# A change to a kernel

A Trainium2 kernel in raw Bass. Each change is traced through the code before it is run; then its result is given, and at the end why.

## The inputs

From the reference program:

~~~python
D_MODEL = 1024
BATCH = 1
SEQ = 256
DEPTH = 2
CHUNK = 64
N_MIXERS = 2
DA_HEADS = 8
DA_HEAD_DIM = 64
DA_V_DIM = 2 * DA_HEAD_DIM
DA_PROJ = 3 * DA_HEADS * 2 * DA_HEAD_DIM
Q_BLOCK = 128
GLA_HEADS = 4
GLA_KEY_WIDTH = D_MODEL // 2
GLA_VAL_WIDTH = D_MODEL
GLA_DK = GLA_KEY_WIDTH // GLA_HEADS
GLA_DV = GLA_VAL_WIDTH // GLA_HEADS
GLA_PROJ = 2 * GLA_KEY_WIDTH + 2 * GLA_VAL_WIDTH
GLA_GATE_RANK = 16
GLA_TAU = 16.0
FFN_DIM = 2816
N_EXPERTS = 8
TOP_K = 2
EXPERT_DIM = 3584
EXPERT_BLOCK = 256
NORM_EPS = 1e-6
kernel_name = "hybrid_diffattn_gla_moe_adaln_encoder"
_drawn_inputs = setup_inputs
def setup_inputs(seed: int = 0) -> dict:
    key = jax.random.key(seed)
    ks = iter(jax.random.split(key, 40))
    n_a = (DEPTH + 1) // 2
    n_b = DEPTH // 2
    D = D_MODEL
    def nrm(shape, scale):
        return jax.random.normal(next(ks), shape, jnp.float32) * scale
    def gain(shape):
        return 1.0 + nrm(shape, 0.05)
    return {
        "x": nrm((BATCH, SEQ, D), 1.0),
        "c": nrm((BATCH, D), 1.0),
        "ada_w": nrm((DEPTH, D, 6 * D), D ** -0.5),
        "ada_b": nrm((DEPTH, 6 * D), 0.02),
        "norm1_g": gain((DEPTH, D)),
        "norm2_g": gain((DEPTH, D)),
        "da_w_in": nrm((n_a, D, DA_PROJ), D ** -0.5),
        "da_q_gain": gain((n_a, 2, DA_HEAD_DIM)),
        "da_k_gain": gain((n_a, 2, DA_HEAD_DIM)),
        "da_lam_q1": nrm((n_a, DA_HEAD_DIM), 0.1),
        "da_lam_k1": nrm((n_a, DA_HEAD_DIM), 0.1),
        "da_lam_q2": nrm((n_a, DA_HEAD_DIM), 0.1),
        "da_lam_k2": nrm((n_a, DA_HEAD_DIM), 0.1),
        "da_subln_g": gain((n_a, DA_V_DIM)),
        "da_w_out": nrm((n_a, DA_HEADS * DA_V_DIM, D), (DA_HEADS * DA_V_DIM) ** -0.5),
        "gla_w_in": nrm((n_b, D, GLA_PROJ), D ** -0.5),
        "gla_w_a1": nrm((n_b, D, GLA_GATE_RANK), D ** -0.5),
        "gla_w_a2": nrm((n_b, GLA_GATE_RANK, GLA_KEY_WIDTH), GLA_GATE_RANK ** -0.5),
        "gla_b_a": nrm((n_b, GLA_KEY_WIDTH), 0.1),
        "gla_out_g": gain((n_b, GLA_DV)),
        "gla_w_out": nrm((n_b, GLA_VAL_WIDTH, D), GLA_VAL_WIDTH ** -0.5),
        "ffn_w1": nrm((n_a, D, FFN_DIM), D ** -0.5),
        "ffn_w3": nrm((n_a, D, FFN_DIM), D ** -0.5),
        "ffn_w2": nrm((n_a, FFN_DIM, D), FFN_DIM ** -0.5),
        "moe_router": nrm((n_b, D, N_EXPERTS), D ** -0.5),
        "moe_w1": nrm((n_b, N_EXPERTS, D, EXPERT_DIM), D ** -0.5),
        "moe_w3": nrm((n_b, N_EXPERTS, D, EXPERT_DIM), D ** -0.5),
        "moe_w2": nrm((n_b, N_EXPERTS, EXPERT_DIM, D), EXPERT_DIM ** -0.5),
    }
def setup_inputs(seed=0):
    import zlib
    import numpy as np
    out = dict(_drawn_inputs(seed))
    spreads = {}
    factors = {'da_k_gain': 3.006, 'da_lam_q1': 6.995, 'da_lam_k1': 8.0}
    for name, (base, spread) in spreads.items():
        noise = np.random.default_rng([zlib.crc32(name.encode()), seed]).standard_normal(out[name].shape)
        drawn = base * np.exp(spread * noise) if base else spread * noise
        out[name] = __import__('jax').numpy.asarray(drawn.astype(out[name].dtype))
    for name, factor in factors.items():
        out[name] = (out[name] * factor).astype(out[name].dtype)
    return out
~~~

## The kernel

This version passes the check below. Parts that the changes do not touch are left out, as marked.

~~~python
import math
from contextlib import ExitStack
import concourse.bass as bass
from concourse import mybir
ALU = mybir.AluOpType
ACT = mybir.ActivationFunctionType
AX_X = mybir.AxisListType.X
F32 = mybir.dt.float32
F32R = mybir.dt.float32r
I32 = mybir.dt.int32
P = 128
D = 1024
S = 256
TT = S // P
# ... lines 15 to 27 left out
NE = 8
# ... lines 29 to 38 left out
SUB = 1024
PPC = SLOT // SUB
# ... lines 41 to 48 left out
CAPS = {"A": P, "B": HALF, "C": P + XT}
SPREAD_BANKS = {"A": (2, 3, 4, 5), "B": (1, 3, 5, 7), "C": (2, 3, 5, 2)}
# ... lines 51 to 68 left out
def stream_of_expert(kind):
    order = []
    for c in range(ECH):
        if kind == "C":
            order += [(what, c, part) for part in range(parts_of(c)) for what in ("w1", "w3")]
        else:
            order += [(what, c, part) for what in ("w1", "w3") for part in range(parts_of(c))]
# ... lines 76 to 78 left out
def build(nc, t):
# ... lines 80 to 94 left out
    last_slot = {kind: {(what, c): i for i, (what, c, part) in enumerate(orders[kind])} for kind in orders}
    first_slot = {kind: {(what, c): i for i, (what, c, part) in reversed(list(enumerate(orders[kind])))} for kind in orders}
# ... lines 97 to 100 left out
    LIGHT_TURN = {last_slot["B"]["w3", c] + 1: c for c in range(ECH)}
    LIGHT_PT = 6
    SPREAD_AT = 7
# ... lines 104 to 112 left out
    LEFTS = {"A": 0, "B": 2 * PER, "C": 2 * PER // 3}
    GROUPS = [(0,), (1, 2), (3, 4), (5, 6), (7,)] + [(NE + o,) for o in range(OVER)]
    group_in = {group[0] - 1: g for g, group in enumerate(GROUPS) if 0 < group[0] < NE}
    SPLITS = [m for m in range(NE + OVER) if KINDS[m] != "B"]
    rank_of = {m: r for r, m in enumerate(SPLITS)}
    gkeys = [("in1", c) for c in range(6)] + [("out1", c) for c in range(2)]
    GQ = 4 * len(gkeys)
    IN1 = [key for key in gkeys if key[0] == "in1"]
# ... lines 121 to 127 stand in the diff
    in_halves = [k for k in order[0:6] if k[0] == "in0"]
    ada_order = [k for k in order if k[0].startswith("ada") and k not in by_columns]
    ada_rank = {k: i + 1 for i, k in enumerate(ada_order)}
    ROOT = {"norm0": 0, "qk": 1, "sub": 9, "norm1": 13, "norm2": 14, "gla": 15, "norm3": 19}
    with ExitStack() as ctx:
        def sb(name, shape, dt=F32):
            return ctx.enter_context(nc.sbuf_tensor(name, shape, dt))
        def sem(name):
            return ctx.enter_context(nc.semaphore(name))
        with ExitStack() as of_mixers:
            def sb_mixer(name, shape):
                return of_mixers.enter_context(nc.sbuf_tensor(name, shape, F32))
# ... lines 140 to 147 left out
        w_hi = sb("w_hi", [P, PIECES, SUB], F32R)
        w_lo = sb("w_lo", [P, PIECES, SUB], F32R)
        with ExitStack() as of_norms:
            hg_hi = of_norms.enter_context(nc.sbuf_tensor("hg_hi", [P, KT, S], F32R))
            hg_lo = of_norms.enter_context(nc.sbuf_tensor("hg_lo", [P, KT, S], F32R))
        tokens_hi = sb("tokens_hi", [P, 1, SUB], F32R)
        beside_x = sb("beside_x", [P, 2 * SUB])
        tokens_lo = sb("tokens_lo", [P, 1, SUB], F32R)
# ... lines 156 to 161 left out
        NPAR = 8 + 16 + 16 + 96 + 5
        C0, N1, N2, AB, QG = 0, 8, 24, 40, 136
        c_act = sb("c_act", [P, KT])
# ... lines 165 to 171 stand in the diff
        rstd = sb("rstd", [P, KT, S])
        with ExitStack() as of_work:
            work = of_work.enter_context(nc.sbuf_tensor("work", [P, 2, 2048], F32))
# ... lines 175 to 191 left out
        with ExitStack() as of_trunk:
            xT = of_trunk.enter_context(nc.sbuf_tensor("xT", [P, KT, S], F32))
            sq = of_trunk.enter_context(nc.sbuf_tensor("sq", [P, KT, S], F32))
            par = of_trunk.enter_context(nc.sbuf_tensor("par", [P, NPAR], F32))
            tri = of_trunk.enter_context(nc.sbuf_tensor("tri", [P, P], F32))
# ... lines 197 to 204 left out
        psum = [ctx.enter_context(nc.psum_tensor(f"bank{i}", [P, 512], F32)) for i in range(8)]
# ... lines 206 to 213 left out
        landed_beside = [sem(f"landed_beside{i}") for i in range(len(BESIDE))]
# ... lines 215 to 280 left out
        s_gn = sem("s_gn")
        g_hi = sem("g_hi")
        g_lo = sem("g_lo")
        g_free = sem("g_free")
# ... lines 285 to 292 left out
        s_lgr = sem("s_lgr")
        s_lge = sem("s_lge")
# ... lines 295 to 325 left out
        s_eye = sem("s_eye")
# ... lines 327 to 333 left out
        s_ggx = sem("s_ggx")
        s_ggxe = sem("s_ggxe")
        s_tables = sem("s_tables")
        s_xt2 = sem("s_xt2")
# ... lines 338 to 344 stand in the diff
        s_sct_end = sem("s_sct_end")
        s_add_end = sem("s_add_end")
        s_out_end = sem("s_out_end")
        s_chain = sem("s_chain")
        s_achain = sem("s_achain")
        s_gchain = sem("s_gchain")
        dist_i = sq[:, 0, :].bitcast(I32)
        slot_i = sq[:, 1, :].bitcast(I32)
        row_a, row_b = sq[:, 2, 0:P], sq[:, 3, 0:P]
# ... lines 354 to 360 stand in the diff
        wa2 = work[0:GLA_RANK, 1, 1536:2048]
        x_rows = work[:, :, 0:D]
        def att(h):
            w = work[:, h % 2, :]
# ... lines 365 to 369 left out
        la = work[:, 0, 0:1024].rearrange("p (t c) -> p t c", t=TT)
        lz = work[:, 1, 0:1024].rearrange("p (t c) -> p t c", t=TT)
        le = work[:, 1, 1024:2048].rearrange("p (t c) -> p t c", t=TT)
        a1T = work[0:GLA_RANK, 0, 1024:1280]
# ... lines 374 to 379 left out
        kdt = work[:, 0, 0:1024].rearrange("p (g c) -> p g c", g=8)
        am = work[:, 1, 0:1024].rearrange("p (g c) -> p g c", g=8)
        state = [w.rearrange("p (g v) -> p g v", g=GH)
                 for w in (ada_acc[:, 0, :], ada_acc[:, 1, :], work[:, 1, 1024:2048])]
# ... lines 384 to 391 stand in the diff
        xraw = work[:, 1, 0:512]
# ... lines 393 to 407 stand in the diff
            buf = (bufA, bufB)[f // 2 % 2]
            first = 4 * (f // 4) + 2 * (f % 2)
            return buf[:, first:first + 2, :]
# ... lines 411 to 438 left out
        def expert_source(e, kind, i):
            what, c, part = orders[kind][i]
            own = slice(e, e + 1) if isinstance(e, int) else bass.ds(e, 1)
            if what == "w2":
# ... lines 443 to 445 left out
            if n == 1024:
                w = t["moe_" + what].rearrange("e (h k p) n -> e h p k n", p=P, k=FPC)
                return w[own, part, :, :, c0:c0 + n].rearrange("o p k n -> p (o k) n"), FPC, n
            w = t["moe_" + what].rearrange("e (k p) n -> e p k n", p=P)
# ... lines 450 to 458 left out
        def g_raw(q):
            c, j = divmod(q, 4)
            w = slot_view(index[gkeys[c]], KT, FW)
            return w[:, 2 * j:2 * j + 2, :] if c in BY_TOKENS else w[:, :, j * P:(j + 1) * P]
        def g_tiles(q):
# ... lines 464 to 466 left out
            elif q < 16:
# ... lines 468 to 480 left out
        def pieces_of_fill(f):
            c, g = divmod(f - 16, 2)
            return 4 * c + (4 if c in BY_TOKENS else 2 * g + 2)
        def wait_filled(eng, f):
            if f < 16:
                eng.wait_ge(s_fill, f + 1)
            else:
                eng.wait_ge(g_free, pieces_of_fill(f))
# ... lines 489 to 494 left out
        def home(n):
            at = HOMES[n % len(HOMES)]
            return (PRE + at // 2) % SLOTS, at % 2, at - HALVES
        def half_view(n, k, width):
            r, h, further = home(n)
            tile = beside[further] if further >= 0 else ring[:, r, h * 2 * SUB:(h + 1) * 2 * SUB]
            return tile[:, 0:k * width].rearrange("p (k n) -> p k n", k=k)
        def raw_piece(m, q):
            i, p = divmod(q, PPC)
            return half_view(half_no(m, i, p // 2), 2, SUB)[:, p % 2, :]
        def group_of(m):
            return next(g for g, group in enumerate(GROUPS) if m in group)
        def columns_of(m):
            group = GROUPS[group_of(m)]
            first = 0 if m == group[0] else CAPS[KINDS[group[0]]]
            return slice(first, first + (HALF if KINDS[m] == "B" else P))
# ... lines 511 to 524 left out
        def out_no(m):
            return m if m < NE - 1 else m - 1
        def left_no(m, i, h):
            before = sum(LEFTS[KINDS[j]] for j in range(m))
            if KINDS[m] == "B":
                return before + 2 * i + h + 1
            return before + sum(what != "w3" for what, c, part in orders["C"][0:i + 1])
# ... lines 532 to 540 left out
        def wait_half(eng, n):
            r, h, further = home(n)
            before = len(range(r, PRE, SLOTS)) if further < 0 and h == 0 else 0
            eng.wait_ge(arrived(n), 16 * (before + n // len(HOMES) + 1))
        def wait_left(eng, n):
            pair, h = divmod(n - len(HOMES), 2)
            m, i = divmod(pair, PER)
            if KINDS[m] != "B":
# ... lines 549 to 554 left out
        block = ctx.enter_context(nc.Block())
        @block.sync
        def _(sp):
            sp.dma_start(x_rows, t["x"][0].rearrange("(t p) d -> p t d", p=P)).then_inc(s_xin, 16)
            def wait_used(key):
                kind, f = key
                if key in by_columns:
                    sp.wait_ge(s_row, by_columns.index(key) + 1)
                elif kind.startswith("ada"):
                    sp.wait_ge(ada_used, ada_rank[key])
                elif kind in ("w1", "w3", "w2"):
                    sp.wait_ge(lo_done, fpiece[kind, f, ffn_width(f) // P - 1] + 1)
                elif key in gkeys:
                    sp.wait_ge(g_lo, 4 * gkeys.index(key) + 4)
                else:
                    sp.wait_ge(s_fill, 2 * proj_rank[key])
            def load(i, key):
# ... lines 572 to 574 left out
                sp.dma_start(slot_view(i, k, n), src).then_inc(landed[i % SLOTS], 16)
            def load_half(key, half):
# ... lines 577 to 580 left out
                sp.dma_start(slot_view(i, k, n)[:, own, :], src[:, own, :]).then_inc(signal, 16)
            for i, key in enumerate(order):
# ... lines 583 to 589 left out
                if key == ("w1", 1):
                    sp.wait_ge(s_o, H)
                    sp.dma_start(ba_row[:, :], t["gla_b_a"][0:1, :].to_broadcast([P, 512])).then_inc(s_late, 16)
                    sp.dma_start(wa1[:, :, :], t["gla_w_a1"][0].rearrange("(k p) n -> p k n", p=P)).then_inc(s_late, 16)
# ... lines 594 to 599 stand in the diff
                    src, k, width = expert_source(ids[m], KINDS[m], i)
                    for h in range(2):
                        n = half_no(m, i, h)
# ... lines 603 to 609 stand in the diff
                    if m == 0 and i >= PER - NE + 1:
                        j = len(ids)
                        sp.wait_ge(s_places, 1)
                        ids.append(sp.value_load(ovi[0:1, j:j + 1], min_val=0, max_val=NE - 1))
        @block.gpsimd
        def _(pool):
# ... lines 616 to 641 left out
            pool.wait_ge(s_gn, 8)
            link(nc.gpsimd.memset(lower_e, 1.0))
            nc.gpsimd.affine_select(out=before, in_=ones[:], compare_op=ALU.is_gt, fill=0.0, base=0,
                                    pattern=[[1, P]], channel_multiplier=-1)
            nc.gpsimd.affine_select(out=lower_e, in_=lower_e, compare_op=ALU.is_gt, fill=0.0, base=0,
                                    pattern=[[1, NE], [-1, NE]], channel_multiplier=0).then_inc(s_tables, 1)
# ... lines 648 to 660 stand in the diff
            fill = [0]
            pe.wait_ge(s_const, 1)
            pe.wait_ge(s_small, 16 * 9)
# ... lines 664 to 672 left out
            def turn_third(l, third):
# ... lines 674 to 677 left out
                for j in range(8):
                    last = nc.tensor.transpose(psum[banks[j // 4]][:, (j % 4) * P:(j % 4 + 1) * P],
                                               ada_acc[:, n % 2, j * P:(j + 1) * P], ident[:])
# ... lines 681 to 696 left out
            def columns_of_third(r):
# ... lines 698 to 700 left out
                for j in range(4 * (r // 2), 4 * (r // 2) + 4):
                    last = mm(psum[7 - r % 2][:, j:j + 1], ada_acc[:, r % 2, j * P:(j + 1) * P], ones[:, 0:1],
# ... lines 703 to 710 left out
            def half_project(key, ready, token_major, g, parts=(0, 1), inner=range(4)):
# ... lines 712 to 719 left out
                elif f >= 16:
# ... lines 721 to 911 left out
            def hidden(what, f, j):
# ... lines 913 to 974 left out
            def by_pieces(c, js=range(4), ks=range(KT)):
                x_hi, x_lo = (hg_hi, hg_lo) if c < 6 else (o_hi, o_lo)
                for j in js:
# ... lines 978 to 990 left out
                    else:
# ... lines 992 to 995 left out
                        for k in ks:
                            if q == 24:
                                pe.wait_ge(s_gn, k + 1)
# ... lines 999 to 1004 left out
                    if ks[-1] == KT - 1:
                        last.then_inc(g_free, 1)
            pe.wait_ge(g_lo, 2)
            for k in range(KT):
                pe.wait_ge(s_h, 16 + k + 1)
                for j in range(2):
# ... lines 1011 to 1015 left out
                    if k == KT - 1:
                        last.then_inc(g_free, 1)
# ... lines 1018 to 1118 left out
            def tokens_first(n, src, bank, done):
# ... lines 1120 to 1123 left out
                last.then_inc(done, 1)
            pe.wait_ge(s_x, 32)
            for n in range(4):
                if n == 3:
                    pe.wait_ge(s_xa, 1)
# ... lines 1129 to 1139 left out
            pe.wait_ge(s_xa, 4)
# ... lines 1141 to 1174 left out
            def spread(m, host):
                kind, banks = KINDS[m], SPREAD_BANKS[host]
                done = 4 * out_no(m)
                pe.wait_ge(s_eye, out_no(m) + 1)
                for n in range(4):
# ... lines 1180 to 1182 left out
                    if banks[n] in banks[0:n]:
                        pe.wait_ge(s_scb, done + 1)
# ... lines 1185 to 1193 left out
                    last.then_inc(s_sct, 1)
# ... lines 1195 to 1200 left out
            def slots_turned(m):
# ... lines 1202 to 1206 left out
                copies_turned(psum[7], m, columns_of(m), HALF if KINDS[m] == "B" else P).then_inc(s_gg, 1)
# ... lines 1208 to 1257 left out
            def expert(m):
                kind = KINDS[m]
                hosts = 0 < m < NE
                for q in range(EQ):
                    i, p = divmod(q, PPC)
                    what, c, part = orders[kind][i]
                    Q = piece_no(m, q)
                    pe.wait_ge(lo_done, Q + 1)
                    if p == 0 and part == 0:
# ... lines 1267 to 1283 left out
                        else:
                            if c == 0 and m:
                                pe.wait_ge(s_scb, 4 * out_no(m))
# ... lines 1287 to 1317 left out
                    if q in TURN_AT:
# ... lines 1319 to 1322 left out
                        elif m:
                            pe.wait_ge(s_scb, 4 * out_no(m))
# ... lines 1325 to 1350 left out
            def light(m):
                for i in range(PER):
                    at = half_no(m, i, 0)
                    what, c, part = orders["B"][i]
                    if part == 0:
# ... lines 1356 to 1361 left out
                        else:
                            if c == 0:
                                pe.wait_ge(s_scb, 4 * m)
# ... lines 1365 to 1398 left out
                    if i == LIGHT_PT:
                        pe.wait_ge(s_scb, 4 * m)
# ... lines 1401 to 1437 left out
        def _(act):
# ... lines 1439 to 1444 left out
            def rows(dst, r0, src, n):
                act.dma_start(dst[r0:r0 + n, :], src).then_inc(s_small, 16)
# ... lines 1447 to 1467 left out
            def split_up_to(q_end):
                while tiles_done[0] <= min(q_end, FQ - 1):
# ... lines 1470 to 1475 left out
                    A(split_tile(w_hi, q), raw_tile(q), ACT.Copy).then_inc(hi_done, 1)
# ... lines 1477 to 1490 left out
            def evac(f, dst, func=ACT.Copy):
                wait_filled(act, f)
                A(dst, psum[fill_bank(f)][:, :], func).then_inc(s_evac, 1)
            def root(dst, src, kind):
                A(dst, src, ACT.Sqrt, bias=eps[:, kind:kind + 1]).then_inc(s_root, 1)
# ... lines 1496 to 1502 left out
            for b in range(4):
                act.wait_ge(s_xt, b + 1)
                A(xT[:, 2 * b:2 * b + 2, :], psum[b][:, :], ACT.Copy).then_inc(s_x, 2)
# ... lines 1506 to 1508 left out
            def take_row(r):
                act.wait_ge(s_row, r + 1)
                A(ada_acc[:, r % 2, (r // 2) * FW:(r // 2 + 1) * FW], psum[ROW_BANKS[r]][:, :],
                  ACT.Copy).then_inc(s_rowe, 1)
# ... lines 1513 to 1548 left out
            def take_map(h):
                act.wait_ge(s_pt, h + 1)
                A(maps[:, h, :], psum[4][:, 0:3 * P], ACT.Copy).then_inc(s_pte, 1)
            def head_out(h):
# ... lines 1553 to 1556 left out
                A(oT[:, h, :], psum[o_bank(h)][:, 0:S], ACT.Copy).then_inc(s_oe, 1)
# ... lines 1558 to 1566 left out
            def p_split():
# ... lines 1568 to 1571 left out
                elif h == 2:
                    act.wait_ge(s_fill, 12)
                elif h == 3:
# ... lines 1575 to 1577 left out
                A(p_tiles(h)[0], p_raw(h), ACT.Copy).then_inc(p_hi, 1)
                p_done[0] += 1
            def round_heads(g):
                act.wait_ge(s_hn, g + 1)
                A(heads_hi[:, 2 * g:2 * g + 2, :], oT[:, 2 * g:2 * g + 2, :], ACT.Copy).then_inc(s_hr, 1)
# ... lines 1583 to 1642 left out
            for q, (what, f, j) in enumerate(fpieces):
                split_up_to(q + AHEAD)
                if what == "w3":
# ... lines 1646 to 1652 left out
                    A(hid_hi[:, f % 2, j // 2, o:o + S], prod_f[:, g % 4, :], ACT.Copy).then_inc(s_hidh, 1)
            g_done = [0]
            def g_split(q_end):
                while g_done[0] <= min(q_end, GQ - 1):
# ... lines 1657 to 1661 left out
                    elif q < GSLOTS:
                        act.wait_ge(w_free, PIECES + FQ)
                    else:
                        act.wait_ge(g_free, q - GSLOTS + 1)
                    if q == 17:
                        act.wait_ge(s_qd, 3)
                    A(g_tiles(q)[0], g_raw(q), ACT.Copy).then_inc(g_hi, 1)
# ... lines 1669 to 1683 left out
            A(a1T, psum[4][0:GLA_RANK, 0:S], ACT.Copy).then_inc(s_a1e, 1)
# ... lines 1685 to 1696 left out
            for g in range(2):
                A(bT[:, 2 * g:2 * g + 2, :], psum[4 + g][:, :], ACT.Copy)
# ... lines 1699 to 1708 left out
            A(kdt[:, 0:4, :], psum[4][:, :], ACT.Copy)
            A(kdt[:, 4:8, :], psum[5][:, :], ACT.Copy).then_inc(s_kde, 1)
# ... lines 1711 to 1716 left out
            def take_head(g):
                act.wait_ge(s_go, g + 1)
                A(rstd[:, 2 * g:2 * g + 2, :], psum[6 + g % 2][:, :], ACT.Square)
                A(oT[:, 2 * g:2 * g + 2, :], psum[6 + g % 2][:, :], ACT.Copy).then_inc(s_goe, 1)
# ... lines 1721 to 1723 left out
            def round_head(g):
                act.wait_ge(s_of, g + 1)
                at = o_place(2 * g)
                A(o_hi[:, at:at + 2, :], oT[:, 2 * g:2 * g + 2, :], ACT.Copy).then_inc(s_oh, 1)
# ... lines 1728 to 1755 left out
            def split_to(Q_end, m_end):
                while tiles_done[0] <= min(Q_end, piece_no(m_end, EQ - 1)):
                    Q = tiles_done[0]
                    r, q = divmod(Q - FQ, EQ)
# ... lines 1760 to 1762 left out
                    A(w_hi[:, moe_slot(Q), :], raw_piece(SPLITS[r], q), ACT.Copy).then_inc(hi_done, 1)
                    tiles_done[0] += 1
            act.wait_ge(s_gn, 8)
# ... lines 1766 to 1775 left out
            for n in range(4):
                act.wait_ge(s_xt2, n + 1)
                tt, half = divmod(n, 2)
                A(x_acc[:, tt, half * 512:(half + 1) * 512], psum[X_BANKS[n]][:, :], ACT.Copy).then_inc(s_xa, 1)
            shift(3)
            act.wait_ge(s_lgr, 1)
            A(logits, psum[6][:, 0:S], ACT.Copy).then_inc(s_lge, 1)
            for n in range(4):
                act.wait_ge(s_ht, n + 1)
                tt, half = divmod(n, 2)
                A(h_hi[:, tt, half * 512:(half + 1) * 512], psum[H_BANKS[n]][:, :], ACT.Copy).then_inc(s_hth, 1)
# ... lines 1787 to 1789 left out
            def gathered(g):
                act.wait_ge(s_gt, 2 * g + 1)
                for n in range(4 if is_wide(g) else 2):
                    if not is_wide(g):
                        last = A(tokens_hi[:, 0, n * 512:(n + 1) * 512], psum[n][:, :], ACT.Copy)
                        continue
                    for m in GROUPS[g]:
                        own = xb[:, 2 * n:2 * n + 2, :] if KINDS[m] == "B" else tokens_of(tokens_hi, m, n)
                        last = A(own, gathered_bank(g, n)[:, :, columns_of(m)], ACT.Copy)
# ... lines 1799 to 1810 stand in the diff
                if KINDS[m] == "B":
                    last = A(hid_1[0][:, 0, 0:512], y_raw[:, 0:512], ACT.Copy, scale=gcol[:, 0:1])
                else:
                    for half in range(2):
                        own = slice(half * 512, (half + 1) * 512)
                        last = A(hid_1[0][:, 0, own], y_raw[:, own], ACT.Copy, scale=gcol[:, 0:1])
                if KINDS[m] == "C":
                    act.wait_ge(s_ggxe, 1)
                    last = A(hid_1[0][:, 1, 0:512], y_rawx, ACT.Copy, scale=gcol[:, 1:2])
                last.then_inc(s_yh, 1)
            def take_slots(m):
                act.wait_ge(s_gg, m + 1)
                A(PmT[:, :], psum[7][:, 0:S], ACT.Copy)
                A(gcol[:, 0:1], psum[7][:, S:S + 1], ACT.Copy).then_inc(s_gge, 1)
# ... lines 1825 to 1830 left out
            def expert(m, over=None):
                kind = KINDS[m]
                hosts = 0 < m < NE
                m_end = m + 1 if m + 1 < NE and KINDS[m + 1] != "B" else m
                split_to(piece_no(m, AHEAD - 1), m_end)
                for q in range(EQ):
# ... lines 1837 to 1847 stand in the diff
                        for b in range(parts_of(c)):
                            last = A(silu_e[:, b, :], psum[b][:, :], ACT.Silu)
                        last.then_inc(s_esl, 1)
                        if kind == "C":
# ... lines 1852 to 1854 left out
                            A(xraw[:, 0:own_width(c)], psum[4][:, 0:own_width(c)], ACT.Copy).then_inc(s_xr, 1)
                    if q - 1 in TURN_AT:
# ... lines 1857 to 1859 left out
                        for b in range(parts_of(turn)):
                            last = A(hid_1[0][:, turn % 2, b * 512:(b + 1) * 512], psum[banks[b]][:, :], ACT.Copy)
# ... lines 1862 to 1869 left out
                    if q == XPT_AT + 1 and kind == "C":
                        act.wait_ge(s_ggx, 1)
                        A(PmTX[:, :], psum[7][:, 0:S], ACT.Copy)
                        A(gcol[:, 1:2], psum[7][:, S:S + 1], ACT.Copy).then_inc(s_ggxe, 1)
                    if q == GAIN_AT + 1 and m == 0:
                        act.wait_ge(s_g2, 1)
                        for g in range(2):
                            last = A(g2bc[:, g * 512:(g + 1) * 512], psum[6 + g][:, :], ACT.Copy)
                        last.then_inc(s_g2e, 1)
                    if q == GATHER_AT + 1 and m in group_in:
                        gathered(group_in[m])
                    if m >= NE and q % PPC == 1 and SLOTS <= q // PPC - 1 + SLOTS < PER:
# ... lines 1882 to 1889 stand in the diff
                    A(silu_e[:, 0, 0:own_width(c)], psum[0][:, 0:own_width(c)], ACT.Silu).then_inc(s_esl, 1)
                    act.wait_ge(s_et, ECH * m + c + 1)
                    A(hidb[:, c % 2, 0:own_width(c)], psum[4][:, 0:own_width(c)], ACT.Copy).then_inc(s_hdh, 1)
                    if c == 0:
                        take_slots(m)
            def high_end():
                act.wait_ge(s_gge, NE)
                for half in range(2):
                    rows = slice(half * HALF, (half + 1) * HALF)
                    act.wait_ge(s_yt_end, half + 1)
                    A(hid_1[0][rows, 0, 0:512], y_raw[rows, 0:512], ACT.Copy, scale=gcol[rows, 0:1]).then_inc(s_yh_end, 1)
            def overflow(o):
# ... lines 1902 to 1907 left out
                act.wait_ge(s_scb, 4 * out_no(m) + 4)
            def store_end():
                for half in range(2):
                    own = slice(half * 512, (half + 1) * 512)
                    for tt in range(TT):
                        act.wait_ge(s_add_end, 2 * half + tt + 1)
                        act.dma_start(t["out"][0, tt * P:(tt + 1) * P, own], x_acc[:, tt, own]).then_inc(s_out_end, 16)
                act.wait_ge(s_out_end, 16 * 2 * TT)
            gathered(0)
            for m in range(NE):
# ... lines 1918 to 1922 left out
                if KINDS[m] == "B":
# ... lines 1924 to 1937 left out
        def _(dve):
# ... lines 1939 to 1964 left out
            def ada_steps(count):
                for _ in range(count):
                    chunk, k = divmod(ada_done[0], KT)
# ... lines 1968 to 1970 left out
                    acc = ada_acc[:, n % 2, (key[1] % 2) * FW:(key[1] % 2 + 1) * FW]
# ... lines 1972 to 1994 left out
            def gains(n):
                l, second = divmod(n, 2)
# ... lines 1997 to 2005 left out
            def normalise(n, tiles=range(KT)):
                r = sq[:, 0, :] if n == 3 else rstd[:, 0, :]
                if n == 3:
                    dve.wait_ge(g_free, GQ)
# ... lines 2010 to 2030 left out
            v.tensor_copy(ada_acc[:, 0, 0:FW], psum[ROW_BANKS[0]][:, :]).then_inc(s_rowe, 1)
# ... lines 2032 to 2302 left out
            def low_head(g):
                dve.wait_ge(s_oh, g + 1)
                at = o_place(2 * g)
                v.tensor_tensor(o_lo[:, at:at + 2, :], oT[:, 2 * g:2 * g + 2, :],
                                o_hi[:, at:at + 2, :].bitcast(F32), ALU.subtract).then_inc(s_gn, 2)
# ... lines 2308 to 2342 left out
            v.tensor_tensor(cmp_a, other, mine, ALU.is_gt)
            link(v.tensor_tensor(cmp_b, other, mine, ALU.is_equal))
            link(v.tensor_tensor(cmp_b, cmp_b, lower, ALU.mult))
            link(v.tensor_tensor(cmp_a, cmp_a, cmp_b, ALU.add))
            link(v.tensor_reduce(tmp, cmp_a, AX_X, ALU.add))
# ... lines 2348 to 2357 left out
            def dispatch(m):
                for tt in range(TT):
                    if m == 0:
                        place = pos_e[:, tt, 0:1]
                    elif m < NE:
# ... lines 2363 to 2377 left out
            for n in (0, 2, 1, 3):
                tt, half = divmod(n, 2)
# ... lines 2380 to 2400 left out
            def places():
# ... lines 2402 to 2404 left out
                v.tensor_tensor(cmp_a[:, 0], across(held), rows_of(held), ALU.is_gt)
                link(v.tensor_tensor(cmp_b[:, 0], across(held), rows_of(held), ALU.is_equal))
                link(v.tensor_tensor(cmp_b[:, 0], cmp_b[:, 0], lower_e, ALU.mult))
                link(v.tensor_tensor(cmp_a[:, 0], cmp_a[:, 0], cmp_b[:, 0], ALU.add))
                link(v.tensor_reduce(rank, cmp_a[:, 0], AX_X, ALU.add))
                link(v.tensor_tensor(member, across(rank), rows_of(plan[:, 0, :]), ALU.is_equal))
                link(v.tensor_tensor(cmp_a[:, 0], member, across(slot_no[:, 0:NE]), ALU.mult))
                link(v.tensor_reduce(number, cmp_a[:, 0], AX_X, ALU.add))
                v.tensor_copy(ovi[:, 0:NE], number).then_inc(s_places, 1)
            def places_of_tokens():
# ... lines 2415 to 2417 left out
                v.tensor_tensor(cmp_a, by_pass(tmp), members, ALU.mult)
                link(v.tensor_tensor(cmp_b, by_pass(gate[:, :, :]), members, ALU.mult))
                link(v.tensor_reduce(pos_m[:, :, :], cmp_a, AX_X, ALU.add))
                v.tensor_reduce(gate_m[:, :, :], cmp_b, AX_X, ALU.add).then_inc(s_gs, 1)
# ... lines 2422 to 2425 left out
            def overflow_table():
# ... lines 2427 to 2429 left out
                link(v.tensor_tensor(cmp_a[:, 0], member, across(counts), ALU.mult))
                link(v.tensor_reduce(over_m, cmp_a[:, 0], AX_X, ALU.add))
                link(v.tensor_tensor(over_m, over_m, caps, ALU.is_gt))
                link(v.tensor_tensor(cmp_a[:, 0], lower_e, across(over_m), ALU.mult))
                link(v.tensor_reduce(earlier, cmp_a[:, 0], AX_X, ALU.add))
# ... lines 2435 to 2439 left out
                link(v.tensor_tensor(cmp_a[:, 0, 0:OVER], is_o,
                                     number.rearrange("p (o m) -> p o m", o=1).to_broadcast(triples), ALU.mult))
                link(v.tensor_reduce(rt[:, 3, OVER:2 * OVER], cmp_a[:, 0, 0:OVER], AX_X, ALU.add))
# ... lines 2443 to 2446 left out
                v.tensor_tensor(cmp_a[:, :, 0:OVER], beyond.rearrange("p t (o m) -> p t o m", o=1).to_broadcast(all_o), these,
                                ALU.mult)
                link(v.tensor_tensor(cmp_b[:, :, 0:OVER],
                                     gate_m[:, :, :].rearrange("p t (o m) -> p t o m", o=1).to_broadcast(all_o), these, ALU.mult))
                link(v.tensor_reduce(pos_o[:, :, :], cmp_a[:, :, 0:OVER], AX_X, ALU.add))
                link(v.tensor_reduce(gate_o[:, :, :], cmp_b[:, :, 0:OVER], AX_X, ALU.add))
            def split_to(Q_end, m_end):
                while tiles_done[0] <= min(Q_end, piece_no(m_end, EQ - 1)):
                    Q = tiles_done[0]
                    r, q = divmod(Q - FQ, EQ)
# ... lines 2457 to 2460 left out
            def gathered(g):
# ... lines 2462 to 2465 left out
                for n in range(4 if is_wide(g) else 2):
# ... lines 2467 to 2473 left out
                    for m in GROUPS[g]:
                        if KINDS[m] == "B":
# ... lines 2476 to 2483 left out
            def scaled_half(dst, bank, half):
                rows = slice(half * HALF, (half + 1) * HALF)
                return v.tensor_tensor(dst[rows, :], psum[bank][rows, :], g2bc[rows, half * 512:(half + 1) * 512], ALU.mult)
            def raw_out(m):
                if KINDS[m] != "A":
                    dve.wait_ge(slot_left, slots_done(m, PER - 1))
                if KINDS[m] != "B":
                    dve.wait_ge(w_free, PIECES + piece_no(m, EQ - 1) + 1)
                for half in range(2):
                    own = slice(half * 512, (half + 1) * 512)
                    if KINDS[m] == "B":
                        last = scaled_half(y_raw[:, 0:512], 2, half)
                    else:
                        last = v.tensor_tensor(y_raw[:, own], psum[2 + half][:, :], g2bc[:, own], ALU.mult)
                if KINDS[m] == "C":
                    for half in range(2):
                        last = scaled_half(y_rawx, 5, half)
                last.then_inc(s_yt, 1)
            def low_out(m):
                dve.wait_ge(s_yh, out_no(m) + 1)
                for half in range(1 if KINDS[m] == "B" else 2):
                    own = slice(half * 512, (half + 1) * 512)
                    last = v.scalar_tensor_tensor(hid_1[1][:, 0, own], y_raw[:, own], gcol[:, 0:1],
                                                  hid_1[0][:, 0, own].bitcast(F32), ALU.mult, ALU.subtract)
                if KINDS[m] == "C":
# ... lines 2509 to 2514 stand in the diff
                def low(half):
                    rows = slice(half * HALF, (half + 1) * HALF)
                    dve.wait_ge(s_yh_end, half + 1)
                    v.scalar_tensor_tensor(hid_1[1][rows, 0, 0:512], y_raw[rows, 0:512], gcol[rows, 0:1],
                                           hid_1[0][rows, 0, 0:512].bitcast(F32), ALU.mult,
                                           ALU.subtract).then_inc(s_eye_end, 1)
                def add(half, tt):
                    dve.wait_ge(s_sct_end, 2 * half + tt + 1)
# ... lines 2523 to 2529 stand in the diff
                low(1)
                for half in range(2):
                    for tt in range(TT):
                        add(half, tt)
            def expert(m):
                kind = KINDS[m]
                hosts = 0 < m < NE
                m_end = m + 1 if m + 1 < NE and KINDS[m + 1] != "B" else m
                split_to(piece_no(m, AHEAD - 1), m_end)
                for q in range(EQ):
                    if q == 0 and hosts:
# ... lines 2541 to 2546 stand in the diff
                        dve.wait_ge(s_esl, ECH * m + c + 1)
                        dve.wait_ge(w_free, PIECES + piece_no(m, q) + 1)
                        for b in range(parts_of(c)):
                            last = v.tensor_tensor(silu_e[:, b, :], silu_e[:, b, :], psum[6 + b][:, :], ALU.mult)
# ... lines 2551 to 2576 left out
                        for j in GROUPS[group_in[m]]:
                            dispatch(j)
                    if q == LOW_AT + 1 and m in group_in:
                        gathered(group_in[m])
# ... lines 2581 to 2586 stand in the diff
                for c in range(ECH):
                    own = silu_e[:, 0, 0:own_width(c)]
                    dve.wait_ge(s_esl, ECH * m + c + 1)
                    dve.wait_ge(slot_left, slots_done(m, last_slot["B"]["w3", c]))
# ... lines 2591 to 2593 left out
            def overflow(o):
# ... lines 2595 to 2602 left out
                for n in range(4):
                    tt, half = divmod(n, 2)
                    dve.wait_ge(s_sct, 4 * out_no(m) + n + 1)
                    dst = x_acc[:, tt, half * 512:(half + 1) * 512]
                    v.tensor_tensor(dst, dst, psum[2 + n][:, :], ALU.add).then_inc(s_scb, 1)
                dve.wait_ge(s_scb, 4 * out_no(m) + 4)
            split_to(piece_no(0, 0), 0)
            gathered(0)
            for m in range(NE):
# ... lines 2612 to 2614 left out
                if KINDS[m] == "B":
# ... lines 2616 to 2647 left out
~~~

## The check

Each version is built for the chip and then run in the instruction-level simulator with its race detector on. The run must end, and the outputs must be finite and agree with the reference within bounds. A version can fail by a data race, a semaphore race, a deadlock, NaN or inf, wrong values, a read of memory that it has not written, or a refusal by the build. The simulator fills memory that was never written with NaN and refuses most reads of bytes that still belong to an earlier tile.

## Change 1, to the kernel above

~~~diff
--- before.py
+++ after.py
@@ -121,7 +121,7 @@
     BY_TOKENS = (2, 3)
     GSLOTS = 3
     HALVES = 2 * SLOTS
-    BESIDE = ("x",)
+    BESIDE = ("x", "out")
     HOMES = list(range(8)) + [HALVES + i for i in range(len(BESIDE))] + list(range(8, HALVES))
     proj_rank = {k: i + 1 for i, k in enumerate([k for k in order if k[0][:-1] in ("in", "out")])}
     by_columns = [k for k in order[0:6] if k[0] == "ada0"]
@@ -165,7 +165,9 @@
         lam = sb("lam", [P, 4])
         fold = sb("fold", [P, NE])
         mod = sb("mod", [P, 2, 48])
-        ada_acc = sb("ada_acc", [P, 2, 1024])
+        with ExitStack() as of_layers:
+            ada_acc = of_layers.enter_context(nc.sbuf_tensor("ada_acc", [P, 2, 1024], F32))
+        beside_out = sb("beside_out", [P, 2 * SUB])
         cols = sb("cols", [P, 4, KT])
         eps = sb("eps", [P, 4])
         gq = sb("gq", [P, 8])
@@ -338,7 +340,6 @@
         s_xa = sem("s_xa")
         s_sct = sem("s_sct")
         s_scb = sem("s_scb")
-        s_add = sem("s_add")
         s_yt_end = sem("s_yt_end")
         s_yh_end = sem("s_yh_end")
         s_eye_end = sem("s_eye_end")
@@ -354,7 +355,7 @@
         c_wide = work[:, 0, 1024:1280].rearrange("p (k c) -> p k c", k=KT)
         lam_in = maps[:, 0, 0:4 * DH].rearrange("p (j d) -> p j d", j=4)
         router = work[:, 0, 1280:1536].rearrange("p (k n) -> p k n", k=KT)
-        logits = ada_acc[:, 1, 0:S]
+        logits = work[:, 1, 1024:1024 + S]
         lam_pr = maps[:, 1, 0:2 * DH].rearrange("p (j d) -> p j d", j=2)
         ba_row = work[:, 0, 1280:1792]
         wa1 = work[:, 0, 1792:1920].rearrange("p (k n) -> p k n", k=KT)
@@ -384,8 +385,7 @@
         x_acc = rstd[:, :, :].rearrange("p (t k) s -> p t (k s)", t=TT)
         g2bc = work[:, 0, 0:1024]
         silu_e = work[:, 0, 1024:2048].rearrange("p (b n) -> p b n", b=2)
-        y_raw = ada_acc[:, 0, :]
-        scattered = ada_acc[:, 1, :].rearrange("p (b n) -> p b n", b=2)
+        y_raw = work[:, 0, 1024:2048]
         before, lower_e = work[:, 1, 0:P], earlier_e[:, :].rearrange("p (e o) -> p e o", e=NE)
         diag = work[:, 1, 512:1536].rearrange("p (k c) -> p k c", k=KT)
         hidb = work[:, 1, 0:1024].rearrange("p (b n) -> p b n", b=2)
@@ -393,15 +393,15 @@
         hidx = work[:, 1, 512:1024].rearrange("p (b j n) -> p b j n", b=2, j=4)
         xb = work[:, 1, 1024:1536].rearrange("p (k n) -> p k n", k=KT)
         xc = work[:, 1, 1536:1792].rearrange("p (k n) -> p k n", k=KT)
-        y_rawx = silu_e[:, 1, :]
+        y_rawx = work[:, 1, 512:1024]
         hid_1 = [w[:, :, :, :].rearrange("p c b n -> p c (b n)") for w in (hid_hi, hid_lo)]
-        beside = (beside_x,)
+        beside = (beside_x, beside_out)
         hg_1 = [w[:, :, :].rearrange("p (b k) s -> p b (k s)", b=2) for w in (hg_hi, hg_lo)]
         heads_hi, heads_lo = [w[:, :, :, :].rearrange("p c b (h s) -> p (c b h) s", s=S) for w in (hid_hi, hid_lo)]
         o_hi = h_hi[:, :, :].rearrange("p t (k s) -> p (t k) s", s=S)
         o_lo = w_hi[:, 1:3, :].rearrange("p b (k s) -> p (b k) s", s=S)
-        cmp_a = ada_acc[:, 0, 0:128].rearrange("p (t e o) -> p t e o", t=TT, e=NE)
-        cmp_b = ada_acc[:, 0, 128:256].rearrange("p (t e o) -> p t e o", t=TT, e=NE)
+        cmp_a = work[:, 1, 1536:1664].rearrange("p (t e o) -> p t e o", t=TT, e=NE)
+        cmp_b = work[:, 1, 1664:1792].rearrange("p (t e o) -> p t e o", t=TT, e=NE)
         def fill_bank(f):
             return f % 2 if 4 <= f < 12 else f % 4
         def qk_tiles(f):
@@ -594,6 +594,11 @@
                     sp.dma_start(wa2[:, :], t["gla_w_a2"][0]).then_inc(s_late, 16)
             sp.wait_ge(s_blank, 1)
             sp.dma_start(router[:, :, 0:NE], t["moe_router"][0].rearrange("(k p) n -> p k n", p=P)).then_inc(s_router, 16)
+            def wait_vacated(what):
+                if what == "x":
+                    sp.wait_ge(g_free, 4 * len(IN1))
+                elif what == "out":
+                    sp.wait_ge(s_gn, 8)
             ids = [0]
             for m in range(NE):
                 for i in range(PER):
@@ -603,7 +608,7 @@
                         if n >= len(HOMES):
                             wait_left(sp, n)
                         elif HOMES[n] >= HALVES:
-                            sp.wait_ge(g_free, 4 * len(IN1))
+                            wait_vacated(BESIDE[HOMES[n] - HALVES])
                         elif HOMES[n] % 2 == 0:
                             wait_used(order[PRE - SLOTS + HOMES[n] // 2])
                         load_expert_half(sp, n, src, k, width)
@@ -648,13 +653,6 @@
             for k in range(KT):
                 last = nc.gpsimd.tensor_scalar(diag[:, k, :], ident[:], mod[:, 1, 40 + k:41 + k], None, ALU.mult)
             last.then_inc(s_dg, 1)
-            pool.wait_ge(s_xa, 4)
-            for m in range(1, NE):
-                for n in range(4):
-                    tt, half = divmod(n, 2)
-                    dst = x_acc[:, tt, half * 512:(half + 1) * 512]
-                    pool.wait_ge(s_scb, 4 * (m - 1) + n + 1)
-                    nc.gpsimd.tensor_tensor(dst, dst, scattered[:, n % 2, :], ALU.add).then_inc(s_add, 1)
         @block.tensor
         def _(pe):
             mm = nc.tensor.matmul
@@ -1799,12 +1797,6 @@
                         if KINDS[m] == "C":
                             last = A(xc[:, 2 * n:2 * n + 2, :], gathered_bank(g, n)[:, :, further_columns_of(m)], ACT.Copy)
                 last.then_inc(s_gh, 1)
-            def take_spread(m, host, n):
-                done = 4 * out_no(m) + n
-                act.wait_ge(s_sct, done + 1)
-                if done > 1:
-                    act.wait_ge(s_add, done - 1)
-                A(scattered[:, n % 2, :], psum[SPREAD_BANKS[host][n]][:, :], ACT.Copy).then_inc(s_scb, 1)
             def high_out(m):
                 act.wait_ge(s_yt, out_no(m) + 1)
                 act.wait_ge(s_gge, m + 1)
@@ -1837,11 +1829,11 @@
                     i, p = divmod(q, PPC)
                     if q == 2 and hosts:
                         high_out(m - 1)
-                    if 0 <= q - SPREAD_AT - 1 < 4 and hosts:
-                        take_spread(m - 1, kind, q - SPREAD_AT - 1)
                     split_to(piece_no(m, q + AHEAD), m_end)
                     if q in SILU_AT[kind]:
                         c = SILU_AT[kind][q]
+                        if c == 0 and hosts:
+                            act.wait_ge(s_eye, out_no(m - 1) + 1)
                         act.wait_ge(w_free, PIECES + piece_no(m, q))
                         if c or m:
                             act.wait_ge(s_et, ECH * m + c)
@@ -1882,8 +1874,7 @@
                         load_over(over[m - NE], m, q // PPC - 1 + SLOTS)
             def light(m):
                 high_out(m - 1)
-                for n in range(4):
-                    take_spread(m - 1, "B", n)
+                act.wait_ge(s_eye, out_no(m - 1) + 1)
                 for c in range(ECH):
                     act.wait_ge(slot_left, slots_done(m, last_slot["B"]["w1", c]))
                     act.wait_ge(s_et, ECH * m + c)
@@ -2509,6 +2500,15 @@
                     last = v.scalar_tensor_tensor(hid_1[1][:, 1, 0:512], y_rawx, gcol[:, 1:2],
                                                   hid_1[0][:, 1, 0:512].bitcast(F32), ALU.mult, ALU.subtract)
                 last.then_inc(s_eye, 1)
+            def take_spread(m, host, n):
+                tt, half = divmod(n, 2)
+                dst = x_acc[:, tt, half * 512:(half + 1) * 512]
+                if n == 0 and m:
+                    dve.wait_ge(s_scb, 4 * out_no(m))
+                elif n == 0:
+                    dve.wait_ge(s_xa, 4)
+                dve.wait_ge(s_sct, 4 * out_no(m) + n + 1)
+                v.tensor_tensor(dst, dst, psum[SPREAD_BANKS[host][n]][:, :], ALU.add).then_inc(s_scb, 1)
             def out_end():
                 def scaled(half):
                     scaled_half(y_raw[:, 0:512], 2, half).then_inc(s_yt_end, 1)
@@ -2523,7 +2523,7 @@
                     dst = x_acc[:, tt, half * 512:(half + 1) * 512]
                     v.tensor_tensor(dst, dst, psum[4 - 4 * half + tt][:, :], ALU.add).then_inc(s_add_end, 1)
                 dve.wait_ge(slot_left, slots_done(NE - 1, PER - 1))
-                dve.wait_ge(s_add, 4 * (NE - 1))
+                dve.wait_ge(s_scb, 4 * (NE - 1))
                 scaled(0)
                 scaled(1)
                 low(0)
@@ -2541,6 +2541,8 @@
                         raw_out(m - 1)
                     if q == 3 and hosts:
                         low_out(m - 1)
+                    if 0 <= q - SPREAD_AT - 1 < 4 and hosts:
+                        take_spread(m - 1, kind, q - SPREAD_AT - 1)
                     split_to(piece_no(m, q + AHEAD), m_end)
                     if q in PROD_AT:
                         c = PROD_AT[q]
@@ -2581,6 +2583,8 @@
             def light(m):
                 raw_out(m - 1)
                 low_out(m - 1)
+                for n in range(4):
+                    take_spread(m - 1, "B", n)
                 if m == 1:
                     dve.wait_ge(s_eye, 1)
                     overflow_table()
~~~

### Trace

**Step 1. The hunks, in order.**
- `BESIDE` gains `"out"`. `HOMES` grows by one entry, to `HALVES + 2`, with `landed_beside` following the length of `BESIDE`.
- `ada_acc` moves into a stack that closes at once. `beside_out` (2·1024·4 = 8192 bytes per partition) follows it, and `ada_acc` is 8192 bytes too, so `beside_out` takes its place.
- `s_add` is removed.
- `logits` moves from `ada_acc[:, 1, 0:S]` to `work[:, 1, 1024:1280]`.
- `y_raw` moves to `work[:, 0, 1024:2048]`, and `scattered` goes.
- `y_rawx` moves to `work[:, 1, 512:1024]`, `beside` gets a second tile, and `cmp_a` and `cmp_b` move to `work[:, 1, 1536:1792]`.
- SP gets `wait_vacated`.
- Pool loses the x_acc adds.
- ACT loses `take_spread` and gains waits on `s_eye`. DVE gains `take_spread`, which adds straight from PSUM, and `out_end` now waits on `s_scb`.

**Step 2. Is `beside_out` loaded too early?**
Half n = 9 has `HOMES[9] = HALVES + 1`, so SP runs `sp.wait_ge(s_gn, 8)`. `low_head` increments `s_gn` by 2 for each of four heads, after `s_oh`, which sits behind the PSUM reads gated by `s_go`. The GLA states in `ada_acc` feed those heads. Value 8 therefore follows the head matmuls. The printed later users of `ada_acc` have moved. Any user in left-out lines cannot be judged.

**Step 3. Can the new SP wait deadlock?**
SP now stops at n = 9 until `s_gn` is 8. All of `order` and the router load come earlier on that queue, and no printed producer of `s_gn` needs an expert half. `wait_left` uses `n - len(HOMES)` and scales with the list. No cycle appears.

**Step 4. `y_raw` on top of `silu_e`.**
Both are now `work[:, 0, 1024:2048]`. `raw_out(m-1)` waits for `w_free` of the last piece, or `slot_left` for a B, and PE's transposes of `silu_e` come before those. In the other direction, ACT writes `silu_e` for c = 0 only after `act.wait_ge(s_eye, out_no(m - 1) + 1)`. `low_out` raises `s_eye` after its last read of `y_raw`, and it first waits for `s_yh`, which `high_out` raises after its own reads of `y_raw`. With m = 1 the value is 1, after `low_out(0)`. `light` has the same wait before its loop. Both directions are held.

**Step 5. `y_rawx` on `work[:, 1, 512:1024]`.**
It shares bytes with `hidx` and with the upper half of `hidb`. `raw_out` for a C waits for both `slot_left` and `w_free`, so the old contents are used up. In `light`, the `hidb` copies follow the `s_eye` wait. Writers of `hidx` are left out, but the c = 0 silu wait precedes ACT's work on the next expert's hidden values.

**Step 6. The spread on DVE.**
`v.tensor_tensor(dst, dst, psum[...])` has one PSUM input and one SBUF input with fp32 output, which is legal. The first addition waits for `s_xa >= 4`, since ACT wrote `x_acc`. Later experts wait for `s_scb >= 4 * out_no(m)`. The end waits for 4·7 = 28, which matches seven spreads of four increments. For host C, banks are (2, 3, 5, 2), and PE waits for `s_scb` before reusing bank 2. This closes.

**Step 7. Who else uses `work[:, 1, 1024:1280]` while logits live there?**
`diag = work[:, 1, 512:1536]` has KT = 8 blocks of 128 columns, where block k starts at 512 + 128k. Block 4 is 1024:1152 and block 5 is 1152:1280. Those are exactly the 256 columns of the new `logits`. Before the change, logits were in `ada_acc` and did not meet `diag`.

**Step 8. When is `diag` written?**
Pool's sequence is `pool.wait_ge(s_gn, 8)`, the `lower_e` and `before` instructions ending in `.then_inc(s_tables, 1)`, and then directly `for k in range(KT): ... tensor_scalar(diag[:, k, :], ...)` with `s_dg` at the end. Lines 642 to 650 are all visible, and no wait on another engine stands between. Pool writes blocks 4 and 5 as soon as `s_gn` is 8.

**Step 9. When are logits written?**
ACT runs `act.wait_ge(s_lgr, 1)` and then `A(logits, psum[6][:, 0:S], ACT.Copy).then_inc(s_lge, 1)`. That follows the out projection and norm3. The printed ACT waits before it name `s_gn`, `s_xt2` and `s_lgr`, none raised by the diag instructions. Even a PE wait on `s_tables` would not cover diag, because that increment comes before those writes. Only a wait on `s_dg` could.

**Step 10. Could `diag` be finished with before logits?**
Its product is copied from `psum[6 + g]` into `g2bc` in ACT's `expert` at `q == GAIN_AT + 1 and m == 0`. Bank 6 also held the logits, copied out before expert 0. Gain products made before the logits would lose bank 6 to them, so PE reads `diag` after the logits copy. `diag` is live across the logits write.

**Step 11. Both possible orders.**
If Pool writes first, the likely timing, logits replace blocks 4 and 5 and the gain for features 512 to 767 is garbage. If Pool writes later, it can destroy logits still to be read. No printed line orders Pool's writes with ACT's, so the race detector has an unordered write-write pair across engines. The Trainium skill's architecture overview says engines run in parallel and synchronise only through semaphores.

**Step 12. Remaining places.**
`cmp_a` and `cmp_b` lie outside `diag` but on `xc` (1536:1792). DVE's `places` and `overflow_table` write there while ACT's `gathered` may fill `xc` for a C. The kinds and the call site of `places` are left out, so this stays open.

**Step 13. Weighing.**
The logits and diag overlap is certain from printed slices. The missing ordering should be reported as a data race before outputs are compared. If an unseen early wait on `s_dg` ordered the two writes, the corrupted gain would instead give wrong values. The forecast is a data race on `work[:, 1, 1024:1280]`.

Verdict before the run: it fails with a data race (chance of passing: 4 in 100).

### Result

The version failed with a data race.

~~~text
RaceCondition: Single-core race (core 0)
WRITE(work) without proper synchronization with prior op WRITE(work) which is Pool instruction #43, but this WRITE is only synchronized with Pool instructions through #35.
Prior Instruction I-1728 :  PL TensorScalarPtr out=[dt.float32@work_set+3072:[[4096, 128], [1, 128]]] in=[dt.float32@ident_set:[[128, 128], [1, 128]], dt.float32@mod_set+92:[[96, 128], [1, 1]]] op0=AluOpType.mult reverse0=False op1=AluOpType.bypass reverse1=False apply_transpose=False is_tensor_scalar_addr=False is_scalar_tensor_tensor=False is_tensor_tensor_scan=False negate_second_output=False 
Current Instruction I-13273 : ACT Activation wait:S[s_lgr]>=1 out=[dt.float32@work_set+3072:[[4096, 128], [1, 256]]] in=[dt.float32@bank6_set:[[512, 128], [1, 256]], 0, 1, 0] func=ActivationFunctionType.Copy  update:S[s_lge]++1
~~~

## Trying a fix

Steps 7 to 9 found this fault. Both writes start at `work_set+3072`, element 2048·0 + 768 in bytes, which is row 0 only if work were flat: 3072 is block 2 of `diag` with `work` counted from `work[:, 0]`? No: the partition row holds 4096 elements and the message counts elements, so 3072 is `work[:, 1, 1024]`, the start of `diag[:, 4, :]` and of `logits`. Pool #43 wrote 128 columns; ACT covers Pool only through #35. Step 12's neighbour is mended too: `cmp_a` and `cmp_b` lie on `xc`.

~~~diff
--- before.py
+++ after.py
@@ -356,5 +356,5 @@
         lam_in = maps[:, 0, 0:4 * DH].rearrange("p (j d) -> p j d", j=4)
         router = work[:, 0, 1280:1536].rearrange("p (k n) -> p k n", k=KT)
-        logits = work[:, 1, 1024:1024 + S]
+        logits = work[:, 1, 1536:1536 + S]
         lam_pr = maps[:, 1, 0:2 * DH].rearrange("p (j d) -> p j d", j=2)
         ba_row = work[:, 0, 1280:1792]
@@ -401,6 +401,6 @@
         o_hi = h_hi[:, :, :].rearrange("p t (k s) -> p (t k) s", s=S)
         o_lo = w_hi[:, 1:3, :].rearrange("p b (k s) -> p (b k) s", s=S)
-        cmp_a = work[:, 1, 1536:1664].rearrange("p (t e o) -> p t e o", t=TT, e=NE)
-        cmp_b = work[:, 1, 1664:1792].rearrange("p (t e o) -> p t e o", t=TT, e=NE)
+        cmp_a = work[:, 1, 1792:1920].rearrange("p (t e o) -> p t e o", t=TT, e=NE)
+        cmp_b = work[:, 1, 1920:2048].rearrange("p (t e o) -> p t e o", t=TT, e=NE)
         def fill_bank(f):
             return f % 2 if 4 <= f < 12 else f % 4
~~~

`logits` now starts where `diag` ends, at 1536. It shares bytes only with `xc`, which `gathered` fills after PE has used the logits for the routing. The comparison tables take 1792:2048, which no printed view of the expert phase names, so they cannot overwrite `xc`. The space total is unchanged. The risk is a left-out user of those columns or of the old `ada_acc`, or another overlap that this race hid. A pass is somewhat more likely than not. Chance of passing: 62 in 100.

The patched version passed the check.

The run confirms the patched version for the checker only; it was not run on a chip. Moving `logits` cures the overlap with `diag`, adds no wait and gives up nothing. The `cmp_a` and `cmp_b` hunk was not run alone: their overlap with `xc` is printed, but a fault there is a guess at left-out lines. The hunk also keeps the tables off `logits`, whose new columns, 1536 to 1791, are exactly where change 1 had put them.

The cause's "element 2048·0 + 768 in bytes" and "block 2 of `diag`" are false: 3072 = 2048 + 1024, block 4. The forecast's "shares bytes only with `xc`" omits `wa2`, `le`, `state`'s third view and the whole-row view `w` in `att` for odd `h`.

## Why change 1 failed

The deciding rule comes from the message and the Trainium skill's architecture overview: engines run in parallel, and only semaphores order them. The kernel before the change has the same `diag` lines; there, logits in `ada_acc` kept the two writes on different bytes.

A chip would be exposed too, since its engines have no other ordering. Likely Pool writes first and the logits then spoil two blocks of `diag` if they are still unread; written the other way round, the logits are at risk.

The trace in hindsight. The forecast before the run was right. Steps 7 to 9 decided it: the 256 shared columns, Pool's start at `s_gn`, and no printed wait on `s_dg`.

Step 10 proves less than "so PE reads `diag` after the logits copy": bank 6 fits only g = 0, while blocks 4 and 5 (features 512 to 767) likely go to bank 7. The PE lines are left out, so Step 11's "is garbage" is likely only.

Step 9's "The printed ACT waits before it name `s_gn`, `s_xt2` and `s_lgr`" lists only the nearest; `s_xt`, `s_row` and more are printed earlier, none being `s_dg`.

Step 12's doubt about `cmp_a` and `xc` stays open: the patched version moves the tables away, so its pass does not show whether the old place was at fault. Steps 4 and 5 leaned on left-out PE and `hidx` lines. Step 5's list of what `y_rawx` shares bytes with also omits blocks 0 to 3 of `diag`.

To carry over. When a change moves a scratch view into a shared buffer, intersect its columns with every other view of that buffer, and for each overlap between two engines find the semaphore wait, direct or through a third engine, that orders their accesses, a write against a read as well as a write against a write.
